# A change to a kernel

A Trainium2 kernel in raw Bass. Each change is traced through the code before it is run; then its result is given, and at the end why.

## The inputs

From the reference program:

~~~python
D_MODEL = 1024
BATCH = 1
SEQ = 1024
DEPTH = 1
N_MIXERS = 2
CHUNK = 64
NORM_EPS = 1e-6
ML_HEADS = 4
ML_QK_DIM = D_MODEL // (2 * ML_HEADS)
ML_V_DIM = D_MODEL // ML_HEADS
ML_QK_WIDTH = ML_HEADS * ML_QK_DIM
ML_V_WIDTH = ML_HEADS * ML_V_DIM
ML_PROJ = 2 * ML_QK_WIDTH + 2 * ML_V_WIDTH + 2 * ML_HEADS
ML_GATE_CAP = 15.0
GDN_K_HEADS = 8
GDN_V_HEADS = 16
GDN_HEAD_DIM = 128
GDN_KEY_WIDTH = GDN_K_HEADS * GDN_HEAD_DIM
GDN_VAL_WIDTH = GDN_V_HEADS * GDN_HEAD_DIM
GDN_CONV_DIM = 2 * GDN_KEY_WIDTH + GDN_VAL_WIDTH
GDN_CONV_WIDTH = 4
GDN_PROJ = GDN_CONV_DIM + GDN_VAL_WIDTH + 2 * GDN_V_HEADS
D_FF = ((8 * D_MODEL + 3 * 256 - 1) // (3 * 256)) * 256
N_ML_LAYERS = (DEPTH + N_MIXERS - 1) // N_MIXERS
N_GDN_LAYERS = DEPTH // N_MIXERS
kernel_name = 'hybrid_mlstm_gdn_adaln_block'
_drawn_inputs = setup_inputs
def setup_inputs(seed: int = 0) -> dict:
    key = jax.random.key(seed)
    ks = jax.random.split(key, 20)
    f32 = jnp.float32
    def nrm(k, shape, scale):
        return jax.random.normal(k, shape, f32) * scale
    x = nrm(ks[0], (BATCH, SEQ, D_MODEL), 1.0)
    c = nrm(ks[1], (BATCH, D_MODEL), 1.0)
    ada_w = nrm(ks[2], (DEPTH, D_MODEL, 6 * D_MODEL), 0.5 * D_MODEL ** -0.5)
    ada_b = nrm(ks[3], (DEPTH, 6 * D_MODEL), 0.02)
    ml_w_in = nrm(ks[4], (N_ML_LAYERS, D_MODEL, ML_PROJ), D_MODEL ** -0.5)
    i_bias = nrm(ks[5], (N_ML_LAYERS, ML_HEADS), 0.1)
    f_bias = jnp.linspace(3.0, 6.0, ML_HEADS, dtype=f32)[None, :] + nrm(ks[6], (N_ML_LAYERS, ML_HEADS), 0.1)
    ml_b_if = jnp.concatenate([i_bias, f_bias], axis=-1)
    ml_norm_w = 1.0 + nrm(ks[7], (N_ML_LAYERS, ML_V_WIDTH), 0.02)
    ml_w_out = nrm(ks[8], (N_ML_LAYERS, ML_V_WIDTH, D_MODEL), ML_V_WIDTH ** -0.5)
    gdn_w_in = nrm(ks[9], (N_GDN_LAYERS, D_MODEL, GDN_PROJ), D_MODEL ** -0.5)
    gdn_conv_w = nrm(ks[10], (N_GDN_LAYERS, GDN_CONV_WIDTH, GDN_CONV_DIM), GDN_CONV_WIDTH ** -0.5)
    gdn_a_log = jnp.log(jax.random.uniform(ks[11], (N_GDN_LAYERS, GDN_V_HEADS), f32, 1.0, 16.0))
    dt = jnp.exp(jax.random.uniform(ks[12], (N_GDN_LAYERS, GDN_V_HEADS), f32,
                                    math.log(1e-3), math.log(1e-1)))
    gdn_dt_bias = dt + jnp.log(-jnp.expm1(-dt))
    gdn_norm_w = 1.0 + nrm(ks[13], (N_GDN_LAYERS, GDN_HEAD_DIM), 0.02)
    gdn_w_out = nrm(ks[14], (N_GDN_LAYERS, GDN_VAL_WIDTH, D_MODEL), GDN_VAL_WIDTH ** -0.5)
    ffn_w_gate_up = nrm(ks[15], (DEPTH, D_MODEL, 2 * D_FF), D_MODEL ** -0.5)
    ffn_w_down = nrm(ks[16], (DEPTH, D_FF, D_MODEL), D_FF ** -0.5)
    final_norm_w = 1.0 + nrm(ks[17], (D_MODEL,), 0.02)
    return {'x': x, 'c': c, 'ada_w': ada_w, 'ada_b': ada_b,
            'ml_w_in': ml_w_in, 'ml_b_if': ml_b_if, 'ml_norm_w': ml_norm_w, 'ml_w_out': ml_w_out,
            'gdn_w_in': gdn_w_in, 'gdn_conv_w': gdn_conv_w, 'gdn_a_log': gdn_a_log,
            'gdn_dt_bias': gdn_dt_bias, 'gdn_norm_w': gdn_norm_w, 'gdn_w_out': gdn_w_out,
            'ffn_w_gate_up': ffn_w_gate_up, 'ffn_w_down': ffn_w_down, 'final_norm_w': final_norm_w}
def setup_inputs(seed=0):
    import zlib
    import numpy as np
    out = dict(_drawn_inputs(seed))
    spreads = {}
    factors = {}
    for name, (base, spread) in spreads.items():
        noise = np.random.default_rng([zlib.crc32(name.encode()), seed]).standard_normal(out[name].shape)
        drawn = base * np.exp(spread * noise) if base else spread * noise
        out[name] = jnp.asarray(drawn.astype(out[name].dtype))
    for name, factor in factors.items():
        out[name] = (out[name] * factor).astype(out[name].dtype)
    return out
~~~

## The kernel

This version passes the check below. Parts that the changes do not touch are left out, as marked.

~~~python
from contextlib import ExitStack
import concourse.bass as bass
from concourse import mybir
F32 = mybir.dt.float32
F32R = mybir.dt.float32r
ALU = mybir.AluOpType
ACT = mybir.ActivationFunctionType
P = 128
D = 1024
S = 1024
NT = S // P
KD = D // P
NH = 4
DK = 128
DV = 256
# ... lines 16 to 18 left out
HALF = 512
UW = 2 * D
EPS = 1e-6
CAP = 15.0
MASKED = 1e30
U_HEAD = 3
# ... lines 25 to 32 stand in the diff
    with ExitStack() as ctx:
        base = (nc.sbuf_base + 63) // 64 * 64
        ctx.enter_context(nc.sbuf_tensor("arena", [P, (212800 - 64) // 4], F32))
# ... lines 36 to 40 left out
        wH = at("wH", [P, 3, UW], 65536, F32R)
        wL = at("wL", [P, 3, UW], 90112, F32R)
# ... lines 43 to 46 left out
        hg = at("hg", [P, NT, D], G0)
        sc2 = at("sc2", [P, D], G0)
        sh2 = at("sh2", [P, D], G0 + 4096)
        hn2 = at("hn2", [P, 2, D], G0 + 8192)
# ... lines 51 to 63 left out
        acc = at("acc", [P, HALF], X0 + 28704)
        x2 = at("x2", [P, NT, D], X0)
        gb = at("gb", [P, D], X0 + 32768)
# ... lines 67 to 69 left out
        wg_raw = at("wg_raw", [P, KD, GATE_ROWS], X0 + 35072)
# ... lines 71 to 81 left out
        ones = at("ones", [P, P], Z0 + 11808)
        maskb = at("maskb", [P, P], Z0 + 12320)
        nwb = at("nwb", [P, DV], Z0 + 12832)
        brow = at("brow", [P, HALF], Z0 + 13856)
        adarow = at("adarow", [P, HALF], Z0 + 15904)
# ... lines 87 to 99 left out
        hrs = at("hrs", [P, NH * NT], Y0 + 1216)
# ... lines 101 to 114 left out
        AD = ctx.enter_context(nc.psum_tensor("AD", [P, HALF], F32))
        QK_BANKS = [O[0], O[1], ST[0], ST[1]]
        Y_BANKS = [OP[0], OP[1], DC, AD]
        XT_BANKS = [ST[0], ST[1], O[0], O[1]]
        MOD_BANKS = [DC, AD]
        GU_BANKS = [O[0], O[1], ST[0], ST[1]]
        def sem(name):
            return ctx.enter_context(nc.semaphore(name))
        c_in, bif_in, wg_in, b1_in = sem("c_in"), sem("bif_in"), sem("wg_in"), sem("b1_in")
        ada0_in = [sem(f"ada0_in{i}") for i in range(4)]
        x_in = [sem(f"x_in{i}") for i in range(NT)]
        x2_in = [sem(f"x2_in{i}") for i in range(4)]
        raw_in = sem("raw_in")
        ada_in = [sem(f"ada_in{i}") for i in range(2)]
        brow_in, rows_out, bc_in, nw_in, mod_out = (sem("brow_in"), sem("rows_out"), sem("bc_in"), sem("nw_in"),
                                                     sem("mod_out"))
        sc2_in, sh2_in, g1_in, g2_in, fw_in = sem("sc2_in"), sem("sh2_in"), sem("g1_in"), sem("g2_in"), sem("fw_in")
        out_done = sem("out_done")
        const_0, const_ok, ones_ok, rows_set = sem("const_0"), sem("const_ok"), sem("ones_ok"), sem("rows_set")
        c_act = sem("c_act")
        b1_ok, acc0_ok, mod1_mm, mod1_ok = sem("b1_ok"), sem("acc0_ok"), sem("mod1_mm"), sem("mod1_ok")
        xT_ok = [sem(f"xT_ok{j}") for j in range(2)]
        m_x, m_H, m_L, sc2_ok = sem("modulated"), sem("modulated_H"), sem("modulated_L"), sem("sc2_ok")
        n_ms, n_var, n_sd, n_rstd, n_hn, n_sh, n_tr, n_H, n_L = (
            sem(f"norm_{s}") for s in ("ms", "var", "sd", "rstd", "scaled", "shifted", "transposed", "H", "L"))
        w_H, w_L, w_scaled = sem("w_H"), sem("w_L"), sem("w_scaled")
        wg_zero, wg_H, wg_L, gates_mm = sem("wg_zero"), sem("wg_H"), sem("wg_L"), sem("gates_mm")
        b15_ok, g_act, g_dve, rT_mm, rT_cp, thr_ok = (sem("b15_ok"), sem("g_act"), sem("g_dve"), sem("rT_mm"),
                                                      sem("rT_cp"), sem("thr_ok"))
        qk_mm, qk_ev, v_mm, v_ev, v_one = sem("qk_mm"), sem("qk_ev"), sem("v_mm"), sem("v_ev"), sem("v_one")
        masked, e_ok, st_mm, kwpt, qs_ok = sem("masked"), sem("e_ok"), sem("st_mm"), sem("kwpt"), sem("qs_ok")
        op_mm, th_ok, gate_ok = sem("op_mm"), sem("th_ok"), sem("gate_ok")
        o_mm, dc_mm, c_ok = sem("o_mm"), sem("dc_mm"), sem("c_ok")
# ... lines 148 to 154 stand in the diff
        def slot(k):
            return k % 3
        def unit_weights(k, width):
            return tuple(w[:, slot(k), :].rearrange("p (k n) -> p k n", n=width) for w in (wH, wL))
        def piece(t, i):
            return t[:, i * D:(i + 1) * D]
# ... lines 161 to 166 left out
        def _(sp):
            def load_unit(u, first=False):
                if not first:
                    sp.wait_ge(w_L, u * 2)
                src = w_units[u] if isinstance(u, int) else w_units[bass.ds(u, 1), :, :].rearrange("a p n -> (a p) n")
                sp.dma_start(raw[:], src).then_inc(raw_in, 16)
            sp.dma_start(craw[:], c_col).then_inc(c_in, 16)
            def ada_first_tile(k):
                if k >= 4:
                    sp.wait_ge(acc0_ok, KD * (k - 3))
                sp.dma_start(ada0[:, k % 4], ada_first[k]).then_inc(ada0_in[k % 4], 16)
            for t in range(NT):
                sp.dma_start(xin[:, t, :], x[t]).then_inc(x_in[t], 16)
                if t == 0:
                    sp.dma_start(b1[:], ada_first_b).then_inc(b1_in, 16)
# ... lines 182 to 184 left out
            sp.dma_start(wg_raw[:], w_gates).then_inc(wg_in, 16)
# ... lines 186 to 189 left out
            def ada_item(h, i, first):
                if not (first and i < 2):
                    sp.wait_ge(acc_ok, h * 16 + i - 1)
# ... lines 193 to 207 stand in the diff
                    sp.wait_ge(rows_out, 32)
                    m_src, s_src, n_src = scan_rows[0, 0:1, :], scan_rows[1, 0:1, :], norm_w[0:1, :]
                else:
                    sp.wait_ge(gate_ok, h * NT)
                    m_src, s_src = (scan_rows[i, bass.ds(h, 1), :] for i in range(2))
                    n_src = norm_w[bass.ds(h, 1), :]
                sp.dma_start(Mb[:], m_src.to_broadcast([P, S])).then_inc(bc_in, 16)
                sp.dma_start(sI[:], s_src.to_broadcast([P, S])).then_inc(bc_in, 16)
                sp.dma_start(nwb[:], n_src.to_broadcast([P, DV])).then_inc(nw_in, 16)
                ada_bias(h, 0, first)
                ada_item(h, 0, first)
                ada_item(h, 1, first)
                load_unit(h * 3 + 4)
                for i in range(2, 16):
# ... lines 222 to 230 stand in the diff
            sp.wait_ge(o_mm, NT * NH)
            sp.wait_ge(dc_mm, (NT - 1) * NH)
            sp.wait_ge(c_ok, (NT - 1) * NH)
            sp.wait_ge(e_ok, NT * NH)
            sp.wait_ge(kwpt, NT * NH)
            sp.wait_ge(qs_ok, (NT - 1) * NH)
            sp.wait_ge(ad_mm, 2 * NH)
# ... lines 238 to 243 stand in the diff
                sp.wait_ge(f_out, t + 1)
                sp.dma_start(out[t], x2[:, t, :]).then_inc(out_done, 16)
            sp.wait_ge(out_done, 16 * NT)
        @block.gpsimd
        def _(pool):
            nc.gpsimd.memset(ones[:], 1.0).then_inc(ones_ok, 1)
# ... lines 250 to 256 left out
                                    pattern=[[1, P]], channel_multiplier=-1).then_inc(const_ok, 1)
            pool.dma_start(bcol[0:NH, :], b_if[0:NH, :]).then_inc(bif_in, 16)
            pool.dma_start(bcol[32:32 + NH, :], b_if[NH:2 * NH, :]).then_inc(bif_in, 16)
            for t in POOL_X:
                pool.wait_ge(n_rstd, t + 1)
# ... lines 262 to 267 stand in the diff
                    pool.wait_ge(m_H, 2 * k + half + 1)
                    if k == 1 and half == 0:
                        pool.wait_ge(m_L, 2)
                    nc.gpsimd.tensor_tensor(hL[:, k, cols], xnT[:, k, cols], hH[:, k, cols].bitcast(F32),
                                            ALU.subtract).then_inc(m_L, 1)
            pool.wait_ge(acc0_ok, KD * KD)
            nc.gpsimd.memset(rows[0:GATE_ROWS, A_, :], 0.0).then_inc(rows_set, 1)
            nc.gpsimd.memset(row(DD), 0.0).then_inc(rows_set, 1)
# ... lines 276 to 282 stand in the diff
                    pool.dma_start(scan_rows[0], row(M_)).then_inc(rows_out, 16)
                pool.wait_ge(bc_in, h * 32 + 32)
                mv = Mb[:].rearrange("p (c l) -> p c l", l=P)
                nc.gpsimd.tensor_tensor(mv, mv, maskb[:].unsqueeze(1).to_broadcast([P, NT, P]),
                                        ALU.add).then_inc(masked, 1)
                pool.wait_ge(qk_ev, h * 4 + 4)
                for c in range(NT + 1):
                    if 1 <= c < NT:
                        if c >= 2:
                            pool.wait_ge(o_mm, h * NT + c - 1)
                        elif not first:
                            pool.wait_ge(o_mm, h * NT)
                        nc.gpsimd.tensor_tensor(qs[:, c % 2, :], qT[:, c * P:(c + 1) * P],
                                                sI[:, c * P:(c + 1) * P], ALU.mult).then_inc(qs_ok, 1)
                    if 1 <= c:
                        pool.wait_ge(hc_ok, h * NT + c)
                        pool.wait_ge(gate_ok, h * NT + c)
# ... lines 300 to 318 stand in the diff
            pool.wait_ge(sh2_in, 16)
            for t in range(NT):
                pool.wait_ge(n_hn, NT + t + 1)
                nc.gpsimd.tensor_tensor(hn2[:, t % 2, :], hn2[:, t % 2, :], sh2[:], ALU.add).then_inc(n_sh, 1)
            pool.wait_ge(n_tr, 4 * NT)
            pool.dma_start(fw[:], final_w.to_broadcast([P, D])).then_inc(fw_in, 16)
            pool.wait_ge(y_g, 4 * NT)
            pool.dma_start(gb[:], mod_rows[6:8, :].rearrange("(o a) n -> o (a n)", o=1).to_broadcast([P, D])).then_inc(g2_in, 16)
            pool.wait_ge(g2_in, 16)
            def scale_down(u, g):
                pool.wait_ge(raw_in, u * 16 + 16)
                rv = raw[:].rearrange("p (f n) -> p f n", n=D)
                nc.gpsimd.tensor_tensor(rv, rv, gb[:].unsqueeze(1).to_broadcast([P, 2, D]),
                                        ALU.mult).then_inc(w_scaled, 1)
            scale_down(U_FF + 3, 0)
            with pool.Fori(1, NG - 1) as g:
# ... lines 335 to 337 left out
        def _(act):
            def split_H(u, k, free=None, pieces=(0, 1), down=None):
                for i in pieces:
# ... lines 341 to 346 left out
                    nc.scalar.copy(piece(wH[:, slot(k), :], i), piece(raw, i)).then_inc(w_H, 1)
# ... lines 348 to 354 left out
            def evac_xT(t, j):
                act.wait_ge(n_tr, 2 * t + j + 1)
                nc.scalar.copy(xnT[:, 4 * j:4 * j + 4, t * P:(t + 1) * P],
                               XT_BANKS[2 * (t % 2) + j][:].rearrange("p (k n) -> p k n", n=P)).then_inc(xT_ok[j], 1)
            for t in range(NT):
# ... lines 360 to 363 left out
                if t:
                    root(t - 1)
# ... lines 366 to 378 stand in the diff
                    act.wait_ge(xT_ok[0], NT)
                elif k == 4:
                    act.wait_ge(xT_ok[1], NT)
# ... lines 382 to 385 left out
                for half in range(2):
                    cols = slice(half * HALF, (half + 1) * HALF)
                    act.wait_ge(m_x, 2 * k + half + 1)
                    nc.scalar.copy(hH[:, k, cols], xnT[:, k, cols]).then_inc(m_H, 1)
# ... lines 390 to 397 left out
            def gates_scalar():
                act.wait_ge(b15_ok, 1)
                for j in range(2):
                    act.wait_ge(gates_mm, j + 1)
                    nc.scalar.activation(rows[0:GATE_ROWS, T_, j * HALF:(j + 1) * HALF], OP[j][0:GATE_ROWS, :],
                                         ACT.Tanh, bias=bcol15[0:GATE_ROWS, :], scale=1.0 / CAP).then_inc(g_act, 1)
# ... lines 404 to 410 left out
            def og_high(t):
                for j in range(2):
                    act.wait_ge(og_tr, 2 * t + j + 1)
                    nc.scalar.copy(hH[:, 4 * j:4 * j + 4, t * P:(t + 1) * P],
                                   og_banks(t)[j][:].rearrange("p (k n) -> p k n", n=P)).then_inc(og_H, 1)
            def head(h, first, last=False):
# ... lines 417 to 427 left out
                for t in range(NT):
                    act.wait_ge(v_mm, h * NT + t + 1)
                    nc.scalar.copy(va[:, t, 0:DV], OP[t % 2][:, 0:DV]).then_inc(v_ev, 1)
# ... lines 431 to 545 left out
        def _(dve):
# ... lines 547 to 553 left out
            def sum1(k, r0, r1):
                for r in range(r0, r1):
                    if r == 0:
                        dve.wait_ge(ada0_in[k % 4], 16 * (k // 4 + 1))
                        if k >= 2:
                            dve.wait_ge(mod1_mm, k - 1)
                        nc.vector.tensor_scalar(acc0[:, k % 2, :], ada0[:, k % 4, 0, :], cact[:, 0:1], None,
                                                ALU.mult).then_inc(acc0_ok, 1)
                    else:
                        dve.wait_ge(acc0_ok, k * KD + r)
                        nc.vector.scalar_tensor_tensor(acc0[:, k % 2, :], ada0[:, k % 4, r, :], cact[:, r:r + 1],
                                                       acc0[:, k % 2, :], ALU.mult, ALU.add).then_inc(acc0_ok, 1)
            def mod_column(k):
                dve.wait_ge(mod1_mm, k + 1)
                if k == 0:
                    dve.wait_ge(b1_ok, 1)
                cols = slice(2 * k, 2 * k + 2)
                nc.vector.tensor_tensor(mod1[:, cols], MOD_BANKS[k % 2][:, cols], b1[:, cols],
                                        ALU.add).then_inc(mod1_ok, 1)
# ... lines 573 to 580 left out
            def low(t):
                for j in range(2):
                    dve.wait_ge(n_H, 2 * t + j + 1)
                    cols = slice(t * P, (t + 1) * P)
                    nc.vector.tensor_tensor(hL[:, 4 * j:4 * j + 4, cols], ST[j][:].rearrange("p (k n) -> p k n", n=P),
                                            hH[:, 4 * j:4 * j + 4, cols].bitcast(F32), ALU.subtract).then_inc(n_L, 1)
            def norm1(t):
                inverse(t)
                if t not in POOL_X:
                    nc.vector.tensor_scalar(xin[:, t, :], xin[:, t, :], rstd[:, t:t + 1], None,
                                            ALU.mult).then_inc(n_hn, 1)
            def evac_xT(t):
                dve.wait_ge(n_tr, 2 * t + 2)
                nc.vector.tensor_copy(xnT[:, 4:8, t * P:(t + 1) * P],
                                      XT_BANKS[2 * (t % 2) + 1][:].rearrange("p (k n) -> p k n",
                                                                             n=P)).then_inc(xT_ok[1], 1)
            def low1(k, half):
                cols = slice(half * HALF, (half + 1) * HALF)
                dve.wait_ge(m_H, 2 * k + half + 1)
                nc.vector.tensor_tensor(hL[:, k, cols], xnT[:, k, cols], hH[:, k, cols].bitcast(F32),
                                        ALU.subtract).then_inc(m_L, 1)
            for t in range(NT + 1):
# ... lines 603 to 606 left out
                if t >= 3:
                    evac_xT(t - 3)
                if t == NT - 1:
                    dve.wait_ge(b1_in, 16)
                    b1_scale = b1[:].rearrange("p (k m) -> p k m", m=2)[:, :, 0:1]
# ... lines 612 to 626 stand in the diff
            sum1(1, 2, KD)
            mod_column(1)
            split_L(0, 0, pieces=(1,))
            sum1(2, 0, KD)
            mod_column(2)
            sum1(3, 0, KD)
            sum1(4, 0, KD)
            for k in range(3, KD):
                mod_column(k)
                if k + 2 < KD:
                    sum1(k + 2, 0, KD)
            dve.wait_ge(bif_in, 32)
            nc.vector.tensor_scalar(bcol15[:], bcol[:], 1.0 / CAP, None, ALU.mult).then_inc(b15_ok, 1)
            split_L(1, 1)
            def gates_rows():
                dve.wait_ge(g_act, 4)
                dve.wait_ge(rows_set, 4)
                nc.vector.tensor_tensor_scan(row(NB), row(MR), row(NL), 0.0, ALU.mult, ALU.add).then_inc(g_dve, 1)
                dve.wait_ge(g_dve, 1)
                nc.vector.scalar_tensor_tensor(row(A_), row(T_), CAP, row(NB), ALU.mult, ALU.add).then_inc(g_dve, 1)
                nc.vector.tensor_scalar(rows[0:NH, DD, P:S:P], rows[0:NH, NB, P - 1:S - 1:P], -1.0, None,
                                        ALU.mult).then_inc(g_dve, 1)
# ... lines 649 to 652 left out
                nc.vector.tensor_tensor(mp[0:NH, 1:NT], rows[0:NH, M_, P - 1:S - 1:P], rows[0:NH, DD, P:S:P],
                                        ALU.add).then_inc(rT_cp, 1)
                dve.wait_ge(rT_cp, 1)
                nc.vector.tensor_tensor(row(SI).rearrange("p (c l) -> p c l", l=P),
                                        mp[0:NH, :].unsqueeze(2).to_broadcast([NH, NT, P]),
                                        row(M_).rearrange("p (c l) -> p c l", l=P), ALU.subtract).then_inc(g_dve, 1)
                nc.vector.tensor_tensor(row(A_, 32, 32 + NH), row(NB), row(M_), ALU.subtract).then_inc(g_dve, 1)
            def gates_columns():
                dve.wait_ge(rT_mm, 1)
                for n, t in enumerate((aT, tT)):
                    ins = nc.vector.tensor_copy(t[:].rearrange("p (h c) -> p c h", h=NH),
# ... lines 664 to 669 stand in the diff
                                        ALU.add).then_inc(h_var, 1)
            def head_rstd(b):
                dve.wait_ge(h_sd, b + 1)
                nc.vector.reciprocal(four(hsd, 4 * b), four(hsd, 4 * b)).then_inc(h_rs, 1)
# ... lines 674 to 684 stand in the diff
                    cols = slice(t * P, (t + 1) * P)
                    nc.vector.tensor_tensor(hL[:, 4 * j:4 * j + 4, cols],
                                            og_banks(t)[j][:].rearrange("p (k n) -> p k n", n=P),
                                            hH[:, 4 * j:4 * j + 4, cols].bitcast(F32), ALU.subtract).then_inc(og_L, 1)
            def head(h, first, last=False):
                if first:
                    nc.vector.memset(va[:, :, DV:DV + 1], 1.0).then_inc(v_one, 1)
# ... lines 692 to 694 left out
                    split_L(h * 3 + 3, 0)
                    dve.wait_ge(thr_ok, 1)
# ... lines 697 to 702 stand in the diff
                    dve.wait_ge(e_ok, n + 1)
                    if c >= 2:
# ... lines 705 to 709 left out
                    nc.vector.tensor_scalar(kw[:, c % 2, :], ST[c % 2][:, P:2 * P], E[:, c % 2, P - 1:P], None, ALU.mult)
                    nc.vector.tensor_tensor(PT[:, c % 2, :], ST[c % 2][:, 0:P], E[:, c % 2, :],
                                            ALU.mult).then_inc(kwpt, 1)
                def state(c):
                    dve.wait_ge(dc_mm, h * (NT - 1) + c + 1)
                    if c == 0:
                        if not first:
                            dve.wait_ge(o_mm, h * NT)
                        nc.vector.tensor_copy(C[:], DC[:, 0:DV + 1]).then_inc(c_ok, 1)
                    else:
                        dve.wait_ge(c_ok, h * (NT - 1) + c)
                        e = (c + 1) * P - 1
                        nc.vector.scalar_tensor_tensor(C[:], C[:], sI[:, e:e + 1], DC[:, 0:DV + 1], ALU.mult,
                                                       ALU.add).then_inc(c_ok, 1)
                def divide(c):
# ... lines 725 to 731 left out
                    nc.vector.tensor_scalar(d, O[c % 2][:, DV:DV + 1], d, None, ALU.max).then_inc(den_ok, 1)
# ... lines 733 to 735 left out
                    if c >= 2:
                        dve.wait_ge(hg_ok, n - 1)
                        dve.wait_ge(hms_ok, n - 1)
                    elif not first:
                        dve.wait_ge(hg_ok, h * NT)
                        dve.wait_ge(hms_ok, h * NT)
                    nc.vector.tensor_scalar(hc[:, c % 2, :], O[c % 2][:, 0:DV], rden[:, c % 2:c % 2 + 1], None,
                                            ALU.mult).then_inc(hc_ok, 1)
                def gating(c):
# ... lines 745 to 748 left out
                    if c >= 2:
                        dve.wait_ge(hg_ok, n - 1)
                    elif not first:
                        dve.wait_ge(hg_ok, h * NT)
                    nc.vector.scalar_tensor_tensor(gate[:, c % 2, :], th[:, c % 2, :], 1.0, nwb[:], ALU.add,
                                                   ALU.mult).then_inc(gate_ok, 1)
                def ada_item(i):
                    n = h * 16 + i
                    dve.wait_ge(ada_in[i % 2], h * 128 + (i // 2) * 16 + 16)
                    k = i % KD
                    if not (first and i == 0):
                        dve.wait_ge(acc_ok, n)
                    if k == 0:
                        if not (first and i == 0):
                            dve.wait_ge(ad_mm, h * 2 + i // KD)
                        nc.vector.tensor_scalar(acc[:], ada[:, i % 2, :], cact[:, 0:1], None,
                                                ALU.mult).then_inc(acc_ok, 1)
# ... lines 766 to 776 stand in the diff
                    if c < NT:
                        weighted(c)
                    if c:
# ... lines 780 to 789 stand in the diff
                        if c == 5:
                            head_var(0)
                        if c == 6:
# ... lines 793 to 802 stand in the diff
            head(NH - 1, False, True)
            def y_tile(n):
                j, t = divmod(n, NT)
                if n == 0:
                    dve.wait_ge(g1_in, 16)
                    dve.wait_ge(hg_ok, NH * NT)
# ... lines 809 to 813 left out
                nc.vector.tensor_tensor(tmp[:, n % 2, :], Y_BANKS[n % 4][:, 0:DV], gb[:, j * DV:(j + 1) * DV],
                                        ALU.mult).then_inc(y_g, 1)
                dve.wait_ge(y_g, n + 1)
                cols = slice(j * DV, (j + 1) * DV)
# ... lines 818 to 826 stand in the diff
                    split_L(U_OUT + 2, 2)
            y_tile(NT - 1)
# ... lines 829 to 838 left out
            for t in range(NT + 2):
                if t < NT:
                    y_tile(3 * NT + t)
                if 1 <= t <= NT:
# ... lines 843 to 847 left out
                    nc.vector.scalar_tensor_tensor(hn2[:, (t - 1) % 2, :], x2[:, t - 1, :], rstd[:, i:i + 1], sc2[:],
                                                   ALU.mult, ALU.mult).then_inc(n_hn, 1)
                if t >= 2:
                    low(t - 2)
            def product(f_count, f, half):
# ... lines 853 to 857 left out
                nc.vector.tensor_tensor(stage[:, f, half * HALF:(half + 1) * HALF], sg[:, half, :],
                                        GU_BANKS[2 * half + 1][:], ALU.mult).then_inc(st_ok, 1)
            def act_low(f_count, f, half):
# ... lines 861 to 863 left out
                nc.vector.tensor_tensor(actL[:, f, cols], stage[:, f, cols], actH[:, f, cols].bitcast(F32),
                                        ALU.subtract).then_inc(a_L, 1)
# ... lines 866 to 904 left out
            def finish(t):
# ... lines 906 to 910 left out
                nc.vector.scalar_tensor_tensor(x2[:, t, :], x2[:, t, :], rstd[:, i:i + 1], fw[:], ALU.mult,
                                               ALU.mult).then_inc(f_out, 1)
# ... lines 913 to 919 left out
        def _(pe):
# ... lines 921 to 941 left out
            def mod_columns(k):
                pe.wait_ge(acc0_ok, KD * (k + 1))
                for m in range(2):
                    ins = nc.tensor.matmul(MOD_BANKS[k % 2][:, 2 * k + m:2 * k + m + 1],
                                           acc0[:, k % 2, m * P:(m + 1) * P], ones[:, 0:1], start=True, stop=True)
                ins.then_inc(mod1_mm, 1)
            def start():
                pe.wait_ge(const_ok, 2)
                for t in range(NT):
                    pe.wait_ge(n_hn, t + 1)
                    for j in range(2):
                        if t >= 2:
                            pe.wait_ge(xT_ok[j], t - 1)
                        for k in range(4):
                            ins = nc.tensor.transpose(XT_BANKS[2 * (t % 2) + j][:, k * P:(k + 1) * P],
# ... lines 957 to 960 left out
                pe.wait_ge(wg_L, 1)
                wg = [w[:, 2, 0:KD * P].rearrange("p (k n) -> p k n", n=P) for w in (wH, wL)]
                ws = unit_weights(0, 2 * DK)
                for k in range(KD):
# ... lines 965 to 968 left out
                    for half in range(2):
                        pe.wait_ge(m_L, 2 * k + half + 1)
                        hs = h_cols(half)(k)
                        last = k == KD - 1
                        for m in range(2):
                            ins = three(QK_BANKS[2 * half + m][:], tuple(w[:, k, m * DK:(m + 1) * DK] for w in ws),
                                        hs, k, k, last)
                            if last:
                                ins.then_inc(qk_mm, 1)
                        ins = three(OP[half][:], tuple(w[:, k, :] for w in wg), hs, k, k, last)
                        if last:
# ... lines 980 to 987 left out
            def row_transposes():
                pe.wait_ge(g_dve, 7)
                for c in range(NT):
                    ins = nc.tensor.transpose(AD[:, c * GATE_ROWS:(c + 1) * GATE_ROWS],
# ... lines 992 to 999 stand in the diff
                    elif t == 1:
                        pe.wait_ge(kwpt, NH * NT)
                    elif t == 2 and j == 1:
                        pe.wait_ge(hc_ok, NH * NT)
                    else:
                        pe.wait_ge(og_L, 2 * (t - 2) + j + 1)
                    for k in range(4):
                        ins = nc.tensor.transpose(og_banks(t)[j][:, k * P:(k + 1) * P],
                                                  hg[:, t, (4 * j + k) * P:(4 * j + k + 1) * P], ident[:])
                    ins.then_inc(og_tr, 1)
            def head(h, first, last=False):
                if first:
                    start()
                else:
                    pe.wait_ge(w_L, h * 6 + 2)
                    pe.wait_ge(hc_ok, h * NT)
# ... lines 1016 to 1021 stand in the diff
                    if t >= 2:
# ... lines 1023 to 1027 left out
                    project(OP[t % 2][:, 0:DV], h_tile(t),
# ... lines 1029 to 1035 left out
                wo = unit_weights(2, DV)
                for c in range(NT):
# ... lines 1038 to 1044 left out
                        pe.wait_ge(th_ok, n - 1)
                    else:
# ... lines 1047 to 1063 stand in the diff
                    if c == 0:
                        pe.wait_ge(v_ev, h * NT + NT)
                    if c >= 2:
                        pe.wait_ge(hc_ok, n - 1)
                    if c:
                        pe.wait_ge(qs_ok, h * (NT - 1) + c)
                        pe.wait_ge(c_ok, h * (NT - 1) + c)
                        nc.tensor.matmul(O[c % 2][:, 0:DV + 1], qs[:, c % 2, :], C[:], start=True, stop=False)
                    nc.tensor.matmul(O[c % 2][:, 0:DV + 1], PT[:, c % 2, :], va[:, c, :], start=(c == 0),
                                     stop=True).then_inc(o_mm, 1)
                    if c < NT - 1:
                        nc.tensor.matmul(DC[:, 0:DV + 1], kw[:, c % 2, :], va[:, c, :], start=True,
                                         stop=True).then_inc(dc_mm, 1)
            head(0, True)
            with pe.Fori(1, NH - 1) as h:
                head(h, False)
            head(NH - 1, False, True)
            def y_tile(n):
# ... lines 1082 to 1084 left out
                if j == 0:
                    pe.wait_ge(og_L, 2 * t + 2)
                if n >= 4:
                    pe.wait_ge(y_g, n - 3)
                else:
                    pe.wait_ge((th_ok, th_ok, c_ok, ad_ev)[n], (NH * NT, NH * NT, NH * (NT - 1), 2 * NH)[n])
# ... lines 1091 to 1096 stand in the diff
                    out_transposes(t + 2)
            for n in range(NT, 3 * NT):
# ... lines 1099 to 1103 left out
            def gate_up(f_count, k, between=(None, None)):
                ws = unit_weights(k, 2 * P)
                for half in range(2):
                    n = f_count * 2 + half
                    for m in range(2):
                        if half == 0 and between[m]:
                            between[m]()
                        if not isinstance(n, int) or n >= 2:
                            pe.wait_ge((sg_ok, st_ok)[m], n - 1)
                        if isinstance(n, int) and n < 2:
# ... lines 1114 to 1175 left out
    first = mods[[1, 0]].reshape(2, KD, P, KD, P).transpose(3, 2, 1, 0, 4).reshape(KD, P, KD, 2 * P)
# ... lines 1177 to 1197 left out
    args.append(nc.dram_tensor("mod_rows", (8, HALF), F32, kind="Internal").ap())
# ... lines 1199 to 1201 left out
~~~

## The check

Each version is built for the chip and then run in the instruction-level simulator with its race detector on. The run must end, and the outputs must be finite and agree with the reference within bounds. A version can fail by a data race, a semaphore race, a deadlock, NaN or inf, wrong values, a read of memory that it has not written, or a refusal by the build. The simulator fills memory that was never written with NaN and refuses most reads of bytes that still belong to an earlier tile.

## Change 1, to the kernel above

~~~diff
--- before.py
+++ after.py
@@ -25,8 +25,7 @@
 U_OUT = U_HEAD * NH
 U_FF = U_OUT + 4
 NU = U_FF + 3 * NG
-ADA_AT = (0, 2, 4, 6, 8, 11, 14, 16, 16)
-POOL_X = ()
+POOL_X = (2, 5)
 GATE_ROWS = 36
 def build(nc, x, c_col, ada_first, ada_first_b, ada_rest, ada_rest_b, w_units, w_gates, b_if, norm_w, final_w, out,
           scan_rows, mod_rows):
@@ -148,7 +147,8 @@
         den_ok, rden_ok, hc_ok, hms_ok, hg_ok = sem("den_ok"), sem("rden_ok"), sem("hc_ok"), sem("hms_ok"), sem("hg_ok")
         acc_ok, ad_mm, ad_ev = sem("acc_ok"), sem("ad_mm"), sem("ad_ev")
         h_var, h_sd, h_rs = sem("h_var"), sem("h_sd"), sem("h_rs")
-        og_n, og_tr, og_H, og_L = sem("og_n"), sem("og_tr"), sem("og_H"), sem("og_L")
+        og_n = [sem(f"og_n{i}") for i in range(2)]
+        og_tr, og_H, og_L = sem("og_tr"), sem("og_H"), sem("og_L")
         y_mm, y_g, y_ev = sem("y_mm"), sem("y_g"), sem("y_ev")
         gu_mm, sg_ok, st_ok, a_H, a_L = sem("gu_mm"), sem("sg_ok"), sem("st_ok"), sem("a_H"), sem("a_L")
         d_mm, d_ev, f_out = sem("d_mm"), sem("d_ev"), sem("f_out")
@@ -193,15 +193,15 @@
                 sp.dma_start(ada[:, i % 2, :],
                                ada_rest[bass.ds(h * 16 + i, 1), :, :].rearrange("a p n -> (a p) n")
                                if not first else ada_rest[i]).then_inc(ada_in[i % 2], 16)
+            def mod_store(n):
+                sp.wait_ge(ad_ev, n + 1)
+                sp.dma_start(mod_rows[bass.ds(n, 1), :] if not isinstance(n, int) else mod_rows[n:n + 1, :],
+                             adarow[0:1, :]).then_inc(mod_out, 16)
             def ada_bias(h, half, first):
                 if not (first and half == 0):
-                    sp.wait_ge(ad_mm, h * 2 + half)
+                    mod_store(h * 2 + half - 1)
                 sp.dma_start(brow[0:1, :], ada_rest_b[bass.ds(h * 2 + half, 1), :] if not first
                                else ada_rest_b[half:half + 1, :]).then_inc(brow_in, 16)
-            def mod_store(h, half, first):
-                sp.wait_ge(ad_ev, h * 2 + half + 1)
-                sp.dma_start(mod_rows[bass.ds(h * 2 + half, 1), :] if not first else mod_rows[half:half + 1, :],
-                               adarow[0:1, :]).then_inc(mod_out, 16)
             def head(h, first):
                 load_unit(h * 3 + 3)
                 if first:
@@ -222,9 +222,7 @@
                     ada_item(h, i, first)
                     if i == 12:
                         load_unit(h * 3 + 5)
-                        mod_store(h, 0, first)
                         ada_bias(h, 1, first)
-                mod_store(h, 1, first)
             head(0, True)
             with sp.Fori(1, NH) as h:
                 head(h, False)
@@ -238,6 +236,7 @@
             for i in range(4):
                 sp.dma_start(x2[:, 2 * i:2 * i + 2, :],
                              x[2 * i:2 * i + 2].rearrange("t p n -> p t n")).then_inc(x2_in[i], 16)
+            mod_store(2 * NH - 1)
             with sp.Fori(U_OUT + 3, NU) as u:
                 load_unit(u)
             for t in range(NT):
@@ -262,6 +261,12 @@
                 pool.wait_ge(n_hn, t)
                 nc.gpsimd.tensor_scalar(xin[:, t, :], xin[:, t, :], rstd[:, t:t + 1], None,
                                         ALU.mult).then_inc(n_hn, 1)
+            pool.wait_ge(wg_in, 16)
+            pool.wait_ge(wg_zero, 2)
+            wgH, wgL = (w[:, 2, 0:KD * P].rearrange("p (k n) -> p k n", n=P)[:, :, 0:GATE_ROWS] for w in (wH, wL))
+            nc.gpsimd.tensor_copy(wgH, wg_raw[:]).then_inc(wg_H, 1)
+            pool.wait_ge(wg_H, 1)
+            nc.gpsimd.tensor_tensor(wgL, wg_raw[:], wgH.bitcast(F32), ALU.subtract).then_inc(wg_L, 1)
             for k in range(1, KD):
                 for half in range(2):
                     cols = slice(half * HALF, (half + 1) * HALF)
@@ -276,7 +281,14 @@
             nc.gpsimd.memset(row(MR), 1.0).then_inc(rows_set, 1)
             pool.wait_ge(rows_set, 3)
             nc.gpsimd.memset(rows[0:NH, MR, 0:S:P], 0.0).then_inc(rows_set, 1)
-            def head(h, first):
+            def head_norm(t):
+                pool.wait_ge(h_rs, 2 * (t // 4) + 2)
+                pool.wait_ge(hg_ok, (NH - 1) * NT + t + 1)
+                hv = hg[:, t, :].rearrange("p (h v) -> p h v", h=NH)
+                rs = hrs[:].rearrange("p (h t) -> p t h", t=NT)[:, t, :]
+                nc.gpsimd.tensor_tensor(hv, hv, rs.unsqueeze(2).to_broadcast([P, NH, DV]),
+                                        ALU.mult).then_inc(og_n[1], 1)
+            def head(h, first, last=False):
                 if first:
                     pool.wait_ge(g_act, 5)
                     pool.dma_start(scan_rows[1], row(SI)).then_inc(rows_out, 16)
@@ -300,19 +312,17 @@
                         dst = (hg[:, c - 1, 0:DV] if first else hg[:, c - 1, bass.ds(h * DV, DV)])
                         nc.gpsimd.tensor_tensor(dst, hc[:, (c - 1) % 2, :], gate[:, (c - 1) % 2, :],
                                                 ALU.mult).then_inc(hg_ok, 1)
+                    if last and c == 7:
+                        head_norm(1)
             head(0, True)
-            with pool.Fori(1, NH) as h:
+            with pool.Fori(1, NH - 1) as h:
                 head(h, False)
+            head(NH - 1, False, True)
+            pool.wait_ge(mod_out, 16 * 2)
+            pool.dma_start(gb[:], mod_rows[0:2, :].rearrange("(o a) n -> o (a n)", o=1).to_broadcast([P, D])).then_inc(g1_in, 16)
+            for t in range(3, NT, 2):
+                head_norm(t)
             pool.wait_ge(mod_out, 16 * 2 * NH)
-            pool.dma_start(gb[:], mod_rows[0:2, :].rearrange("(o a) n -> o (a n)", o=1).to_broadcast([P, D])).then_inc(g1_in, 16)
-            pool.wait_ge(og_n, 2)
-            for t in range(2, NT):
-                pool.wait_ge(h_rs, 2 * (t // 4) + 2)
-                if t == 2:
-                    pool.wait_ge(hg_ok, NH * NT)
-                hv = hg[:, t, :].rearrange("p (h v) -> p h v", h=NH)
-                rs = hrs[:].rearrange("p (h t) -> p t h", t=NT)[:, t, :]
-                nc.gpsimd.tensor_tensor(hv, hv, rs.unsqueeze(2).to_broadcast([P, NH, DV]), ALU.mult).then_inc(og_n, 1)
             pool.wait_ge(og_tr, 2 * NT)
             pool.dma_start(sh2[:], mod_rows[2:4, :].rearrange("(o a) n -> o (a n)", o=1).to_broadcast([P, D])).then_inc(sh2_in, 16)
             pool.dma_start(sc2[:], mod_rows[4:6, :].rearrange("(o a) n -> o (a n)", o=1).to_broadcast([P, D])).then_inc(sc2_in, 16)
@@ -366,13 +376,11 @@
                 if t >= 2:
                     evac_xT(t - 2, 0)
             root(NT - 1)
+            act.wait_ge(xT_ok[1], NT - 2)
             for t in range(NT - 2, NT):
-                evac_xT(t, 0)
+                for j in range(2):
+                    evac_xT(t, j)
             split_H(0, 0, pieces=(0,))
-            act.wait_ge(wg_in, 16)
-            act.wait_ge(wg_zero, 2)
-            wgH = wH[:, 2, 0:KD * P].rearrange("p (k n) -> p k n", n=P)
-            nc.scalar.copy(wgH[:, :, 0:GATE_ROWS], wg_raw[:]).then_inc(wg_H, 1)
             for k in range(KD):
                 act.wait_ge(mod1_ok, k + 1)
                 if k == 0:
@@ -612,15 +620,9 @@
                     nc.vector.tensor_scalar(b1_scale, b1_scale, 1.0, None, ALU.add).then_inc(b1_ok, 1)
                     dve.wait_ge(c_act, 1)
                     sum1(0, 0, 2)
-            sum1(0, 2, 4)
-            evac_xT(NT - 2)
-            sum1(0, 4, KD)
-            evac_xT(NT - 1)
+            sum1(0, 2, KD)
+            mod_column(0)
             split_L(0, 0, pieces=(0,))
-            mod_column(0)
-            dve.wait_ge(wg_H, 1)
-            wgH, wgL = (w[:, 2, 0:KD * P].rearrange("p (k n) -> p k n", n=P)[:, :, 0:GATE_ROWS] for w in (wH, wL))
-            nc.vector.tensor_tensor(wgL, wg_raw[:], wgH.bitcast(F32), ALU.subtract).then_inc(wg_L, 1)
             sum1(1, 0, 2)
             low1(0, 0)
             low1(0, 1)
@@ -664,6 +666,11 @@
                                                 AD[:, 0:NT * GATE_ROWS].rearrange("p (c r) -> p c r", r=GATE_ROWS)
                                                 [:, :, 32 * n:32 * n + NH])
                 ins.then_inc(rT_cp, 1)
+            def mod_row(n):
+                dve.wait_ge(ad_mm, n + 1)
+                if not (isinstance(n, int) and n == 0):
+                    dve.wait_ge(mod_out, n * 16)
+                nc.vector.tensor_copy(adarow[0:1, :], AD[0:1, :]).then_inc(ad_ev, 1)
             def head_var(b):
                 dve.wait_ge(hms_ok, (NH - 1) * NT + 4 * b + 4)
                 nc.vector.tensor_scalar(four(hvar, 4 * b), four(hms, 4 * b), 1.0 / DV, EPS, ALU.mult,
@@ -674,11 +681,11 @@
                 dve.wait_ge(h_rs, 2 * b + 1)
                 nc.vector.tensor_scalar(four(hrs, 4 * b), four(hsd, 4 * b), 0.5, None, ALU.mult).then_inc(h_rs, 1)
             def head_norm(t):
-                dve.wait_ge(h_rs, 2)
+                dve.wait_ge(h_rs, 2 * (t // 4) + 2)
                 dve.wait_ge(hg_ok, (NH - 1) * NT + t + 1)
                 hv = hg[:, t, :].rearrange("p (h v) -> p h v", h=NH)
                 rs = hrs[:].rearrange("p (h t) -> p t h", t=NT)[:, t, :]
-                nc.vector.tensor_tensor(hv, hv, rs.unsqueeze(2).to_broadcast([P, NH, DV]), ALU.mult).then_inc(og_n, 1)
+                nc.vector.tensor_tensor(hv, hv, rs.unsqueeze(2).to_broadcast([P, NH, DV]), ALU.mult).then_inc(og_n[0], 1)
             def og_low(t):
                 for j in range(2):
                     dve.wait_ge(og_H, 2 * t + j + 1)
@@ -697,6 +704,7 @@
                 else:
                     split_L(h * 3 + 2, 2)
                     split_L(h * 3 + 3, 0)
+                    mod_row(h * 2 - 1)
                 def weighted(c):
                     n = h * NT + c
                     dve.wait_ge(st_mm, n + 1)
@@ -766,11 +774,6 @@
                     else:
                         nc.vector.scalar_tensor_tensor(acc[:], ada[:, i % 2, :], cact[:, k:k + 1], acc[:],
                                                        ALU.mult, ALU.add).then_inc(acc_ok, 1)
-                def mod_row(half):
-                    dve.wait_ge(ad_mm, h * 2 + half + 1)
-                    if not (first and half == 0):
-                        dve.wait_ge(mod_out, h * 32 + half * 16)
-                    nc.vector.tensor_copy(adarow[0:1, :], AD[0:1, :]).then_inc(ad_ev, 1)
                 for c in range(NT + 1):
                     if 1 <= c < NT:
                         state(c - 1)
@@ -780,10 +783,10 @@
                         divide(c - 1)
                         gating(c - 1)
                     if c == 5:
-                        mod_row(0)
+                        mod_row(h * 2)
                     if c < NT:
-                        for i in range(ADA_AT[c], ADA_AT[c + 1]):
-                            ada_item(i)
+                        ada_item(2 * c)
+                        ada_item(2 * c + 1)
                     if c in (2, 4):
                         split_L(h * 3 + 4, 1, pieces=(c // 2 - 1,))
                     if last:
@@ -793,10 +796,9 @@
                             head_rstd(0)
                             head_norm(0)
                         if c == 7:
-                            head_norm(1)
+                            head_norm(2)
                 if last:
                     og_low(0)
-                mod_row(1)
             head(0, True)
             with dve.Fori(1, NH - 1) as h:
                 head(h, False)
@@ -818,9 +820,12 @@
                 nc.vector.tensor_tensor(x2[:, t, cols], x2[:, t, cols], tmp[:, n % 2, :], ALU.add).then_inc(y_ev, 1)
             head_var(1)
             og_low(1)
+            mod_row(2 * NH - 1)
             head_rstd(1)
             y_tile(0)
             for t in range(2, NT):
+                if t % 2 == 0 and t + 2 < NT:
+                    head_norm(t + 2)
                 og_low(t)
                 y_tile(t - 1)
                 if t == 5:
@@ -992,8 +997,17 @@
                                               rows[0:GATE_ROWS, A_, c * P:(c + 1) * P],
                                               ident[0:GATE_ROWS, 0:GATE_ROWS])
                 ins.then_inc(rT_mm, 1)
+            def ada_row(n):
+                pe.wait_ge(acc_ok, n * KD + KD)
+                pe.wait_ge(brow_in, n * 16 + 16)
+                if isinstance(n, int) and n == 0:
+                    pe.wait_ge(rT_cp, 2)
+                else:
+                    pe.wait_ge(ad_ev, n)
+                nc.tensor.matmul(AD[0:1, :], ones[:, 0:1], acc[:], start=True, stop=False)
+                nc.tensor.matmul(AD[0:1, :], ones[0:1, 0:1], brow[0:1, :], start=False, stop=True).then_inc(ad_mm, 1)
             def out_transposes(t):
-                pe.wait_ge(og_n, t + 1)
+                pe.wait_ge(og_n[t % 2], t // 2 + 1)
                 for j in range(2):
                     if t == 0:
                         pe.wait_ge(*((hc_ok, NH * NT - 1), (c_ok, NH * (NT - 1)))[j])
@@ -1016,6 +1030,7 @@
                     pe.wait_ge(kwpt, h * NT)
                     for i in range(4):
                         qk(h, i)
+                    ada_row(h * 2 - 1)
                 pe.wait_ge(w_L, h * 6 + 4)
                 wv = unit_weights(1, DV)
                 for t in range(NT):
@@ -1047,17 +1062,8 @@
                         pe.wait_ge(v_ev, h * NT + NT - 1 + c)
                     project(OP[c % 2][:, 0:DV], h_tile(c),
                             lambda k: tuple(w[:, k, :] for w in wo)).then_inc(op_mm, 1)
-                    if c in (4, NT - 1):
-                        half = c // 5
-                        pe.wait_ge(acc_ok, h * 16 + 8 * half + 8)
-                        pe.wait_ge(brow_in, h * 32 + 16 * half + 16)
-                        if first and half == 0:
-                            pe.wait_ge(rT_cp, 2)
-                        else:
-                            pe.wait_ge(ad_ev, h * 2 + half)
-                        nc.tensor.matmul(AD[0:1, :], ones[:, 0:1], acc[:], start=True, stop=False)
-                        nc.tensor.matmul(AD[0:1, :], ones[0:1, 0:1], brow[0:1, :], start=False,
-                                         stop=True).then_inc(ad_mm, 1)
+                    if c == 4:
+                        ada_row(h * 2)
                     if c == NT - 1 and last:
                         out_transposes(0)
                     pe.wait_ge(kwpt, n + 1)
@@ -1091,6 +1097,7 @@
                 ws = unit_weights(j % 3, DV)
                 project(Y_BANKS[n % 4][:, 0:DV], h_tile(t), lambda k: tuple(w[:, k, :] for w in ws)).then_inc(y_mm, 1)
             out_transposes(1)
+            ada_row(2 * NH - 1)
             for t in range(NT):
                 y_tile(t)
                 if t + 2 < NT:
~~~

### Trace

1. Hunks in order.
   - Constants: `ADA_AT` goes; `POOL_X = (2, 5)`.
   - `og_n` becomes two semaphores.
   - SP: `mod_store(n)` now runs inside `ada_bias`, and `mod_store(7)` follows the `x2` loads.
   - Pool: builds `wgH` and `wgL`; gains `head_norm` for odd tiles; its last head is peeled; the `gb` load moves earlier.
   - ACT: evacuates both halves of tiles 6 and 7 and loses the `wgH` copy.
   - DVE: start reordered; `mod_row(n)` delayed for odd rows; two ada items per chunk; `head_norm` on even tiles.
   - PE: `ada_row(n)`, with odd rows delayed into the next head or after `out_transposes(1)`.

2. `POOL_X`. Pool runs `pool.wait_ge(n_rstd, t + 1)`, `pool.wait_ge(n_hn, t)`, then multiplies `xin[:, t, :]` and increments `n_hn`. For t=2 the wait of 2 needs DVE's tiles 0 and 1. For t=5 the wait of 5 is meant for tiles 0, 1, 3, 4 from DVE and 2 from Pool. Pool's own increments are therefore placed after their predecessors. The scalar `rstd[:, t:t+1]` and `xin` are SBUF, which Pool can access. Is DVE's tile 3 held behind Pool's tile 2? PE waits `n_hn` 3 for tile 2, and an early DVE increment for tile 3 could meet it. The printed `norm1` calls `inverse(t)` and then multiplies, with no wait of its own on `n_hn`.

3. Indirect orders for that question. DVE's `evac_xT(2)` sits in loop trip 5, while tile 3's normalisation plausibly belongs to trip 4. ACT's `root(3)` precedes its `evac_xT(2, 0)`. Neither supplies the order. The body of `inverse` (in lines 573 to 580) and lines 603 to 606 are left out, and either can hold a wait on `n_hn`. This remains open: it is a semaphore race if neither does.

4. `xT_ok[1]`. DVE's loop evacuates `t - 3` for t=3 to 8, which is tiles 0 to 5, six increments. ACT then waits `act.wait_ge(xT_ok[1], NT - 2)`, which is 6, before adding the seventh and eighth. PE's transpose of tile 7 waits for 6, and ACT's tile 6 needs only `n_tr` 14. No increments mix and there is no cycle.

5. Gate weights. Pool waits `wg_in` 16 and `wg_zero` 2, the waits that left ACT, then copies, waits `wg_H`, subtracts and increments `wg_L`. PE waits `wg_L` 1 before using both. Operands are SBUF. The later DVE reader of `wg_H` is gone together with its wait. `m_L` is unaffected: Pool still waits `m_L` 2 at k=1.

6. DVE start. `mod_column(0)` now precedes `split_L(0, 0, pieces=(0,))`. It needs `mod1_mm` 1, from PE after `acc0_ok` 8, which `sum1(0, 2, KD)` supplies. The visible `mod_columns` waits on nothing from `split_L`. PE's lines 957 to 960 are left out, so its call place is not seen.

7. Odd ada row, first trip (n=1 in head 1). PE's `ada_row(1)` waits `acc_ok` 16 (head 0's sixteen items), `brow_in` 32 (`ada_bias(0, 1)`, issued at i=12), and `ad_ev` 1 (`mod_row(0)` at c=5). DVE's `mod_row(1)` waits `ad_mm` 2 and `mod_out` 16; the store of row 0 was issued inside `ada_bias(0, 1)`, before its `brow` load. SP in head 1 loads unit 6 first (`w_L` 12, supplied by `split_L(5, 2)` ahead of `mod_row`), then the scan rows, then `mod_store(1)` on `ad_ev` 2. DVE's `split_L(6, 0)` needs that load, which is issued before any wait on `ad_ev`. No cycle.

8. Reuse of `acc`, `brow` and `adarow`. Item 0 of head h waits `ad_mm` 2h, so `ada_row(2h-1)` has read `acc`. `ada_bias` writes `brow` after `ad_ev`, which follows the matmul. `mod_row(n)` waits `mod_out` 16n, the full count of every earlier store; the Trainium skill's DMA page says only the full sixteen means the data landed, and here stores are serialised through `ad_ev`. An intermediate count cannot mislead.

9. Even row, middle trip h=2. Items 0 to 7 are done by c=3, giving `acc_ok` 40. PE at c=4 runs `ada_row(4)`, waiting 40, `brow_in` 80, `ad_ev` 4. DVE's item 8 at c=4 waits `ad_mm` 5, and PE's `ada_row` precedes its own `kwpt` wait for chunk 4. `mod_row(4)` at c=5 waits `mod_out` 64, from `mod_store(3)` at the head's start. SP's i=12 store waits `ad_ev` 5, met before DVE's item 12 at c=6. This moves.

10. Last row. PE runs `out_transposes(1)`, then `ada_row(7)`: `acc_ok` 64, `brow_in` 128, `ad_ev` 7. DVE runs `og_low(1)`, then `mod_row(7)` with `mod_out` 112. SP waits `ad_mm` 8 before overwriting `acc` with `x2`, then stores row 7. PE's `y_tile(3)`, whose bank is `AD`, waits `ad_ev` 8, so the bank is not written before DVE has read it.

11. `og_n`. DVE does tiles 0, 2, 4, 6 and Pool 1, 3, 5, 7; `pe.wait_ge(og_n[t % 2], t // 2 + 1)` asks 1, 2, 3, 4 on each, one engine per semaphore. Tile 4 on DVE is issued at loop t=2, before `og_low(2)`, with `h_rs` 4 from `head_rstd(1)`. PE's `out_transposes(4)` comes after `y_tile(2)`. Pool's `head_norm(1)` at c=7 needs `h_rs` 2 from DVE's c=6 and `hg_ok` 26. DVE's `head_norm(2)` needs `hg_ok` 27, from Pool's c=3. Both progress.

12. Early `gb`. Pool waits `mod_out` 32, rows 0 and 1 landed, after its last `hg` product, which followed `hc_ok` and `gate_ok` 32. `gb` spans X0+32768 to X0+36864. It overlaps `wg_raw`, long dead; `x2` ends at X0+32768 and `acc` at X0+30752. Lines 51 to 63 and 67 to 69 could place another head buffer there; DVE's ada reads precede `hc_ok` 32 in its FIFO queue. No overlap with a live buffer is printed.

13. `sh2` and `sc2` remain behind `mod_out` 128 and `og_tr` 16, so all `hg` reads are over before those bytes change.

14. Weighing. Every rewritten handshake closes with consistent counts, and the `xT_ok` and `og_n` edits keep engines' increments apart. The riskiest access is PE's read of `xin[:, 2, :]` behind `pe.wait_ge(n_hn, t + 1)`: Pool's side is closed by `pool.wait_ge(n_hn, t)`, while DVE's side would have to be closed inside the omitted `inverse` or in lines 603 to 606. Everything printed otherwise holds, so a pass is the forecast, with a semaphore race on `n_hn` as the main alternative.

Verdict before the run: it passes the check (chance of passing: 57 in 100).

### Result

The version failed with a semaphore race.

~~~text
SemaphoreRace: PE (I-3528) waits for semaphore $153 norm_scaled >= 3, which can be met by Pool (I-463) (incremented it to 3) and also by DVE (I-1683) (incremented it to 4): on hardware the wait may pass after either.
~~~

## Trying a fix

Steps 2, 3 and 14 name this race: PE's wait for `norm_scaled` 3 can be met by Pool's tile 2 or DVE's tile 3. DVE must order each increment after a preceding Pool tile: tile 3 needs count 3, and tile 6, the same slip, needs 6.

~~~diff
--- before.py
+++ after.py
@@ -596,4 +596,6 @@
                 inverse(t)
                 if t not in POOL_X:
+                    if t - 1 in POOL_X:
+                        dve.wait_ge(n_hn, t)
                     nc.vector.tensor_scalar(xin[:, t, :], xin[:, t, :], rstd[:, t:t + 1], None,
                                             ALU.mult).then_inc(n_hn, 1)
~~~

DVE waits for 3 before tile 3 and for 6 before tile 6, so every increment follows its predecessors and PE's counts name definite tiles. Pool's tiles need only `n_rstd` and earlier increments, which DVE issues before its new waits, so no cycle appears. The main remaining risk is a second fault in the reordered start or in the early `gb` load, where left-out lines could hold an overlap. Chance of passing: 77 in 100.

The patched version passed the check.

The run confirms that DVE's two waits close the race and that no cycle follows; the patched version was not run on a chip. It cures the fault and keeps the change. DVE's tiles 3 and 6 give up overlap with Pool's 2 and 5. "DVE must order each increment" is too strong: counts split per engine, as with `og_n`, could also serve. Of the five increments of `n_hn` that Pool's tile 5 awaits, DVE issues four and Pool itself one.

## Why change 1 failed

The message shows the rule broken: an increment that a wait does not count must be ordered after that wait, or after the increments that the wait counts. DVE's increment for tile 3 was ordered after neither PE's wait for 3 nor Pool's increment for tile 2. Before change 1, `POOL_X = ()` left every increment of `n_hn` to DVE's in-order queue.

On a chip the result could be wrong (not run). The Trainium skill's architecture page says engines synchronise only through semaphores, so PE could transpose tile 2 of `xin` before or during its scaling.

The trace in hindsight. Steps 2 and 3 reached the right place: they asked whether DVE's tile 3 could meet PE's wait and found no indirect order. Step 14 then forecast a pass, assuming an order might stand in unseen lines, although a found gap with no visible closer weighed towards failure. The printed diff adds Pool as an incrementer without touching `norm1` or adding any DVE wait on `n_hn`. The printed passing kernel had `POOL_X = ()`, where DVE needed none.

Step 2's check that Pool's increments come after their predecessors covered one direction only; successors on DVE stayed free. Step 3 asked about tile 3 alone, but tile 5 had the same flaw, since DVE's tile 6 could supply PE's count of 6. The patched version adds the missing direction at both tiles.

Step 14's claim that every rewritten handshake closes was therefore wrong.

To carry over. When part of a tile loop moves to a second engine that increments the same semaphore, check both directions: the newcomer behind its predecessors, and the first engine's next increment behind the newcomer. In either direction, an order behind the wait that must not count the later increment also serves. If a direction has neither order, a wait on an intermediate count does not tell which tile is ready.
